# A change to a kernel

A Trainium2 kernel in Tile. Each change is traced through the code before it is run; then its result is given, and at the end why.

## The inputs

From the reference program:

~~~python
D_MODEL = 2048
BATCH = 1
SEQ = 256
DEPTH = 1
N_MEM = 256
LRU_WIDTH = D_MODEL
LRU_BLOCKS = 16
LRU_BLOCK_DIM = LRU_WIDTH // LRU_BLOCKS
CONV_WIDTH = 4
LRU_C = 8.0
HEAD_DIM = 128
N_Q_HEADS = 16
N_KV_HEADS = 4
Q_GROUP = N_Q_HEADS // N_KV_HEADS
WINDOW = 128
BLOCK = 128
N_X_HEADS = 4
X_HEAD_DIM = D_MODEL // N_X_HEADS
D_FF = 4 * D_MODEL
N_BRANCH = 3
ROPE_THETA = 10000.0
EPS = 1e-6
SPLITS = (LRU_WIDTH, LRU_WIDTH, N_Q_HEADS * HEAD_DIM, N_KV_HEADS * HEAD_DIM,
          N_KV_HEADS * HEAD_DIM, N_X_HEADS * X_HEAD_DIM, N_BRANCH * D_MODEL)
kernel_name = 'hybrid_rglru_swa_memxattn_block'
~~~

The reference program's inputs, by name, type and shape:

~~~text
x: float32 [1, 256, 2048]
mem: float32 [1, 256, 2048]
positions: int32 [1, 256]
norm_mix_pre: float32 [1, 2048]
norm_mix_post: float32 [1, 2048]
norm_mem: float32 [1, 2048]
w_in: float32 [1, 2048, 15360]
b_gate: float32 [1, 6144]
conv_w: float32 [1, 4, 2048]
conv_b: float32 [1, 2048]
wr_f: float32 [1, 16, 128, 128]
br_f: float32 [1, 16, 128]
wi_f: float32 [1, 16, 128, 128]
bi_f: float32 [1, 16, 128]
lam_f: float32 [1, 2048]
wr_b: float32 [1, 16, 128, 128]
br_b: float32 [1, 16, 128]
wi_b: float32 [1, 16, 128, 128]
bi_b: float32 [1, 16, 128]
lam_b: float32 [1, 2048]
attn_sink: float32 [1, 16]
w_mem_kv: float32 [1, 2048, 4096]
w_br_lru: float32 [1, 2048, 2048]
w_br_attn: float32 [1, 2048, 2048]
w_br_mem: float32 [1, 2048, 2048]
w_out: float32 [1, 2048, 2048]
norm_mlp_pre: float32 [1, 2048]
norm_mlp_post: float32 [1, 2048]
w_up: float32 [1, 2048, 8192]
w_down: float32 [1, 8192, 2048]
~~~

## The kernel

This version passes the check below. Parts that the changes do not touch are left out, as marked.

~~~python
from collections import deque
from contextlib import ExitStack
import concourse.bass as bass
import concourse.tile as tile
from concourse import mybir
from concourse.masks import make_identity
F32 = mybir.dt.float32
F32R = mybir.dt.float32r
BF16 = mybir.dt.bfloat16
I32 = mybir.dt.int32
AF = mybir.ActivationFunctionType
ALU = mybir.AluOpType
AX = mybir.AxisListType
P = 128
S = 256
D = 2048
KT = D // P
HALF = KT * P // 2
NFF = 4
NCH = 344
NPAGE = 29
EPS = 1e-6
MAGIC = 12582912.0
INV_2PI_NUM = 15915494309189533576888376337251436203445964574046
INV_2PI_DEN = 10 ** 50
TWO_PI = 6.2831850051879883
VEC = {}
def _vec_layout():
    at = 0
# ... lines 30 to 37 left out
NVEC = _vec_layout()
def _pieces(bits, count):
    from fractions import Fraction
    rest = Fraction(INV_2PI_NUM, INV_2PI_DEN)
    out = []
    for _ in range(count):
        e = 0
        while abs(rest) * Fraction(2) ** e < 1:
            e += 1
        scale = Fraction(2) ** (e + bits - 1)
        c = Fraction(round(rest * scale)) / scale
        out.append(float(c))
        rest -= c
    return out
class Body:
    def __init__(self, tc, ctx, io):
        self.tc, self.nc, self.io = tc, tc.nc, io
        ec = ctx.enter_context
        self.const = ec(tc.tile_pool(name="const", bufs=1))
        self.wraw = ec(tc.tile_pool(name="wraw", bufs=5))
        self.wsp = ec(tc.tile_pool(name="wsp", bufs=4))
        self.pages = ec(tc.tile_pool(name="pages", bufs=NPAGE))
        self.tmp = ec(tc.tile_pool(name="tmp", bufs=6))
        self.small = ec(tc.tile_pool(name="small", bufs=6))
        self.pmm = ec(tc.tile_pool(name="pmm", bufs=4, space=bass.MemoryType.PSUM))
        self.psc = ec(tc.tile_pool(name="psc", bufs=2, space=bass.MemoryType.PSUM))
        self.ptp = ec(tc.tile_pool(name="ptp", bufs=1, space=bass.MemoryType.PSUM))
        self.pav = ec(tc.tile_pool(name="pav", bufs=1, space=bass.MemoryType.PSUM))
        self.plan = []
        self.held = {}
        self.bg = deque()
    def page_fp(self, name):
        return self.pages.tile([P, 4, S], F32, tag="pg", name=name)
    def page_act(self, name):
        return self.pages.tile([P, 2, 2 * S], F32R, tag="pg", name=name)
    def act(self, name):
        return [None] * 8, name
    def t1(self, name="t1", bufs=None):
        return self.tmp.tile([P, S], F32, tag="t1", name=name)
    def pump(self, n=1):
        for _ in range(n):
            if self.bg:
                self.bg.popleft()()
    def flush(self):
        while self.bg:
            self.bg.popleft()()
    def part(self, src, hi, lo):
        nc = self.nc
        raw = self.wraw.tile([P, HALF], F32, tag="raw", name="raw")
        nc.sync.dma_start(raw, src)
        nc.scalar.activation(hi, raw, AF.Copy)
        nc.vector.tensor_tensor(lo, raw, hi.bitcast(F32), op=ALU.subtract)
    def emit(self, c, h):
        if c >= NCH or (c, h) in self.held:
            return
        wh = self.wsp.tile([P, HALF], F32R, tag="wh", name="wh")
        wl = self.wsp.tile([P, HALF], F32R, tag="wl", name="wl")
        self.part(self.io["wall"][c][:, h * HALF:(h + 1) * HALF], wh, wl)
        self.held[c, h] = (wh, wl)
    def ahead(self):
        for h in range(2):
            self.emit(len(self.plan), h)
    def chunk(self, spec):
        c = len(self.plan)
        self.plan.append(spec)
        for h in range(2):
            self.emit(c, h)
        return [self.held.pop((c, h)) for h in range(2)]
    def mm(self, ps, w, act, k):
        nc = self.nc
        wh, wl = (x[:, (k % 8) * P:(k % 8 + 1) * P] for x in w[k // 8])
# ... lines 109 to 115 left out
    def proj(self, act, spec):
        w = self.chunk(spec)
        ps = self.pmm.tile([P, 2 * S], F32, tag="mm", name="ps")
        for k in range(KT):
            self.mm(ps, w, act, k)
        self.ahead()
        return ps
    def quad(self, act, specs):
        nc = self.nc
        ps = [self.pmm.tile([P, 2 * S], F32, tag="mm", name="ps") for _ in range(4)]
# ... lines 126 to 141 left out
    def proj_one(self, act, spec):
        nc = self.nc
        w = self.chunk(spec)
        ps = self.pmm.tile([P, 2 * S], F32, tag="mm", name="ps")
        o = ps[:, :S]
        for k in range(KT):
# ... lines 148 to 150 left out
            nc.tensor.matmul(o, wh, a[:, S:], start=False, stop=False)
            nc.tensor.matmul(o, wl, a[:, :S], start=False, stop=(k == KT - 1))
        self.ahead()
        return o
    def proj_tok(self, act, specs, pump=2):
        nc = self.nc
        pst = [self.pmm.tile([P, 512], F32, tag="mm", name="pst") for _ in range(2)]
        for ci, spec in enumerate(specs):
            w = self.chunk(spec)
            for kk in range(4):
                k = ci * 4 + kk
                wh, wl = (x[:, (kk % 2) * 512:(kk % 2 + 1) * 512] for x in w[kk // 2])
                a = act[k // 2][:, k % 2, :]
                for t in range(2):
                    xh = a[:, t * P:(t + 1) * P]
                    xl = a[:, S + t * P:S + (t + 1) * P]
                    nc.tensor.matmul(pst[t], xh, wh, start=(k == 0), stop=False)
                    nc.tensor.matmul(pst[t], xh, wl, start=False, stop=False)
                    nc.tensor.matmul(pst[t], xl, wh, start=False, stop=(k == KT - 1))
            self.ahead()
            self.pump(pump)
        return pst
    def ysum(self, ps, out, r=None):
        t = self.t1("evac")
        self.nc.scalar.activation(t, ps[:, S:2 * S], AF.Copy)
        self.nc.vector.tensor_tensor(out, ps[:, :S], t, op=ALU.add)
        if r is not None:
            self.nc.gpsimd.tensor_tensor(out, out, r, op=ALU.mult)
    def split(self, src, hi, lo):
        self.nc.scalar.activation(hi, src, AF.Copy)
        self.nc.vector.tensor_tensor(lo, src, hi.bitcast(F32), op=ALU.subtract)
    def hl(self, act, t):
        a = act[t // 2]
        return a[:, t % 2, :S], a[:, t % 2, S:]
    def v(self, name, i):
        at = VEC[name] + i
        return self.vec[:, at:at + 1]
    def setup(self):
        nc, io = self.nc, self.io
        c = self.const
        self.vec = c.tile([P, NVEC], F32, name="vec")
        nc.sync.dma_start(self.vec, io["vec"])
        self.ones = c.tile([P, P], F32, name="ones")
        nc.gpsimd.memset(self.ones, 1.0)
        self.eps = c.tile([P, 1], F32, name="eps")
        nc.gpsimd.memset(self.eps, EPS)
        self.sink = c.tile([P, 16], F32, name="sink")
        self.nsink = c.tile([P, 16], F32, name="nsink")
        self.pos = c.tile([P, S], I32, name="pos")
        self.freq = c.tile([P, 1], F32, name="freq")
        self.cosr = c.tile([P, S], F32, name="cosr")
        self.sinr = c.tile([P, S], F32, name="sinr")
        self.rate = c.tile([P, 2, 32], F32, name="rate")
    def setup_rest(self):
# ... lines 205 to 210 left out
        self.ident = c.tile([P, P], F32, name="ident")
        make_identity(nc, self.ident)
        self.identb = c.tile([P, P], BF16, name="identb")
        make_identity(nc, self.identb)
        self.masks = []
        for t in range(2):
            m = c.tile([P, P], BF16, name=f"mask{t}")
# ... lines 218 to 224 left out
    def rates(self):
        nc = self.nc
        at = VEC["lam_f"]
        lam = self.vec[:, at:at + 32]
        def sm(name):
            return self.const.tile([P, 32], F32, name=name)
# ... lines 231 to 233 left out
        nc.scalar.activation(z, al, AF.Exp, scale=-1.0)
# ... lines 235 to 246 left out
    def rotary_tasks(self):
        nc = self.nc
        V = nc.vector
        box = {}
        def begin():
            pg = self.page_fp("rot4")
            box["v"] = [pg[:, i, :] for i in range(4)]
            ang, lo, n, acc = box["v"]
            hi = self.page_act("roth")[:, 0, :S]
            box["hi"] = hi.bitcast(F32)
            V.tensor_copy(ang, self.pos)
            V.tensor_scalar(ang, ang, self.freq[:, 0:1], None, op0=ALU.mult)
            V.tensor_copy(hi, ang)
            V.tensor_tensor(lo, ang, hi.bitcast(F32), op=ALU.subtract)
            V.memset(acc, 0.0)
        def whole(name, x):
            def go():
                _, lo, n, acc = box["v"]
                src = box["hi"] if name == "hi" else lo
                V.tensor_scalar(n, src, x, MAGIC, op0=ALU.mult, op1=ALU.add)
                V.tensor_scalar(n, n, -MAGIC, None, op0=ALU.add)
                V.scalar_tensor_tensor(n, src, x, n, op0=ALU.mult, op1=ALU.subtract)
                V.tensor_tensor(acc, acc, n, op=ALU.add)
            return go
        def direct(name, xs):
            def go():
                acc = box["v"][3]
                src = box["hi"] if name == "hi" else box["v"][1]
                for x in xs:
                    V.scalar_tensor_tensor(acc, src, x, acc, op0=ALU.mult, op1=ALU.add)
            return go
        def wave(out, shift):
            def go():
                _, lo, n, acc = box["v"]
                if shift:
                    V.tensor_scalar(acc, acc, shift, None, op0=ALU.add)
                V.tensor_scalar(n, acc, MAGIC, None, op0=ALU.add)
                V.tensor_scalar(n, n, -MAGIC, None, op0=ALU.add)
                V.tensor_tensor(acc, acc, n, op=ALU.subtract)
                nc.scalar.activation(out, acc, AF.Sin, scale=TWO_PI)
                nc.gpsimd.tensor_tensor(out, out, self.rx, op=ALU.mult)
                if not shift:
                    nc.gpsimd.tensor_scalar(out[:64], out[:64], -1.0, None, op0=ALU.mult)
            return go
        c = _pieces(12, 5)
        return ([begin] + [whole("hi", x) for x in c[:3]] + [whole("lo", x) for x in c[:2]]
                + [direct("hi", c[3:]), direct("lo", c[2:4]), wave(self.sinr, 0.0), wave(self.cosr, 0.25)])
    def rstd(self, ps_half, name, bufs=1):
        nc = self.nc
        r = self.tmp.tile([P, S], F32, tag=name, name=name, bufs=bufs)
        nc.scalar.activation(r, ps_half, AF.Sqrt, scale=1.0 / D, bias=self.eps[:, 0:1])
        nc.vector.reciprocal(r, r)
        return r
    def bsum(self, *accs):
        ps = self.psc.tile([P, 2 * S], F32, tag="sc", name="bs")
        for i, a in enumerate(accs):
            self.nc.tensor.matmul(ps[:, :S], self.ones, a, start=(i == 0), stop=(i == len(accs) - 1))
        return ps[:, :S]
    def pair_sq(self, eng, accs, key, y):
        if key not in accs:
            pg = self.page_fp("sq" + key)
            accs[key], accs[key, "t"] = pg[:, 0:2, :], pg[:, 2:4, :]
            eng.tensor_tensor(accs[key], y, y, op=ALU.mult)
        else:
            sq, t = accs[key], accs[key, "t"]
            eng.tensor_tensor(t, y, y, op=ALU.mult)
            eng.tensor_tensor(sq, sq, t, op=ALU.add)
    def square_into(self, acc, y, first):
        nc = self.nc
        if first:
            nc.gpsimd.tensor_tensor(acc, y, y, op=ALU.mult)
        else:
            t = self.t1("sqr")
            nc.gpsimd.tensor_tensor(t, y, y, op=ALU.mult)
            nc.gpsimd.tensor_tensor(acc, acc, t, op=ALU.add)
    def scaled_split(self, src, gcol, hi, lo):
        self.nc.scalar.activation(hi, src, AF.Identity, scale=gcol)
        self.nc.vector.scalar_tensor_tensor(lo, src, gcol, hi.bitcast(F32), op0=ALU.mult, op1=ALU.subtract)
    def by_token(self, r, name):
        nc = self.nc
        col = self.const.tile([P, 2], F32, name=name)
        for t in range(2):
            ps = self.psc.tile([P, 2 * S], F32, tag="sc", name="rt")
            nc.tensor.transpose(ps[:, :P], r[:, t * P:(t + 1) * P], self.ident)
            nc.vector.tensor_copy(col[:, t:t + 1], ps[:, 0:1])
        return col
    def first_act(self):
        nc = self.nc
        hm, accs = [], {}
        pages = [self.page_fp("xp") for _ in range(4)]
# ... lines 337 to 346 left out
        self.accs = accs
        return hm
    def pair_rstd(self, accs, name):
        return self.rstd(self.bsum(*(accs[k][:, i, :] for k in "pd" if k in accs for i in range(2))), name)
    def mem_tasks(self, mn):
        nc = self.nc
        accs, box = {}, {}
        def load(g):
            def go():
                box[g] = self.page_fp("mp")
                nc.sync.dma_start(box[g], self.io["memT"][:, 4 * g:4 * g + 4, :])
                for i in range(2):
                    self.pair_sq(nc.gpsimd, accs, "p", box[g][:, 2 * i:2 * i + 2, :])
            return go
        def norm(k):
            def go():
                if k % 2 == 0:
                    mn.append(self.page_act("mn"))
                self.scaled_split(box[k // 4][:, k % 4, :], self.v("norm_mem", k), *self.hl(mn, k))
            return go
        def stat():
            self.rm = self.pair_rstd(accs, "rm")
            self.rmcol = self.by_token(self.rm, "rmcol")
        out = []
        for g in range(4):
            out.append(load(g))
            out += [norm(4 * g + i) for i in range(4)]
        return out + [stat]
    def lru_group(self, g, hm, ylru, pump):
        nc = self.nc
        xrp = self.tmp.tile([P, 4, 260], F32, tag="xrp", name="xrp", bufs=1)
        nc.gpsimd.memset(xrp[:, :, 0:1], 0.0)
        nc.gpsimd.memset(xrp[:, :, S + 1:S + 3], 0.0)
        xc = self.page_fp("xc")
        xca = [self.page_act("xca") for _ in range(2)]
        gl = self.page_fp("gl")
        def conv(b):
            n = 4 * g + b
            o = xc[:, b, :]
            nc.vector.tensor_scalar(o, xrp[:, b, 0:S], self.v("conv_w", n), self.v("conv_b", n),
                                    op0=ALU.mult, op1=ALU.add)
            for j in range(1, 4):
                nc.vector.scalar_tensor_tensor(o, xrp[:, b, j:j + S], self.v("conv_w", 16 * j + n), o,
                                               op0=ALU.mult, op1=ALU.add)
            self.split(o, *self.hl(xca, b))
        if g == 0:
            pss = self.quad(hm, [("T", "w_in", 0, c) for c in range(4)])
            self.rx = self.pair_rstd(self.accs, "rx")
            self.startup()
            for b in range(4):
                self.ysum(pss[b], xrp[:, b, 1:S + 1], self.rx)
                conv(b)
        else:
            for b in range(4):
                ps = self.proj(hm, ("F", "w_in", (4 * g + b) * P))
                self.ysum(ps, xrp[:, b, 1:S + 1], self.rx)
                conv(b)
                self.pump(pump)
        for b in range(4):
            ps = self.proj(hm, ("F", "w_in", D + (4 * g + b) * P))
            self.ysum(ps, gl[:, b, :], self.rx)
            self.pump(pump)
        rp = [self.page_fp("rp") for _ in range(2)]
        ip = [self.page_fp("ip") for _ in range(2)]
        tt = nc.gpsimd.tensor_tensor
        box = {}
        def gate_weights(i):
            def go():
                pair = [self.pages.tile([P, HALF], F32R, tag="pg", name="gw") for _ in range(2)]
                self.part(self.io["wgate"][g][:, i * HALF:(i + 1) * HALF], *pair)
                box["w", i] = pair
            return go
        def gates(b, d):
            def go():
                n = 4 * g + b
                gh, gw = box["w", b // 2]
                xh, xl = self.hl(xca, b)
                ps = self.psc.tile([P, 2, S], F32, tag="sc", name="gps")
                for m in range(2):
                    at = (b % 2) * 512 + (2 * d + m) * P
                    wh, wl = gh[:, at:at + P], gw[:, at:at + P]
                    nc.tensor.matmul(ps[:, m, :], wh, xh, start=True, stop=False)
                    nc.tensor.matmul(ps[:, m, :], wh, xl, start=False, stop=False)
                    nc.tensor.matmul(ps[:, m, :], wl, xh, start=False, stop=True)
                sfx = "fb"[d]
                nc.scalar.activation(rp[d][:, b, :], ps[:, 0, :], AF.Sigmoid, bias=self.v("br_" + sfx, n))
                nc.scalar.activation(ip[d][:, b, :], ps[:, 1, :], AF.Sigmoid, bias=self.v("bi_" + sfx, n))
            return go
        def decay(d, b):
            def go():
                if b == 0:
                    box["T", d] = self.page_fp("T")
                    tt(ip[d], ip[d], xc, op=ALU.mult)
                T = box["T", d]
                at = 16 * d + 4 * g + b
                nc.scalar.activation(T[:, b, :], rp[d][:, b, :], AF.Tanh, scale=self.rate[:, 0, at:at + 1])
                nc.scalar.activation(rp[d][:, b, :], rp[d][:, b, :], AF.Exp, scale=self.rate[:, 1, at:at + 1])
            return go
        def beta(d):
            def go():
                a2 = self.page_fp("a2")
                tt(a2, rp[d], rp[d], op=ALU.mult)
                T = box["T", d]
                nc.vector.scalar_tensor_tensor(T, a2, 1.0, T, op0=ALU.add, op1=ALU.mult)
            return go
        def root(d):
            def go():
                T = box["T", d]
                nc.scalar.activation(T, T, AF.Sqrt)
                tt(ip[d], ip[d], T, op=ALU.mult)
            return go
        def gelu():
            nc.scalar.activation(gl, gl, AF.Gelu_apprx_tanh)
        def scan(d, b):
            def go():
                a, u, h = rp[d][:, b, :], ip[d][:, b, :], box["T", d][:, b, :]
                if d:
                    a, u, h = a[:, S - 1::-1], u[:, S - 1::-1], h[:, S - 1::-1]
                nc.vector.tensor_tensor_scan(h, a, u, 0.0, op0=ALU.mult, op1=ALU.add)
            return go
        def merge(b2):
            def go():
                s = slice(2 * b2, 2 * b2 + 2)
                tf, tb = box["T", 0], box["T", 1]
                tt(tf[:, s, :], tf[:, s, :], tb[:, s, :], op=ALU.add)
                nc.vector.tensor_tensor(gl[:, s, :], gl[:, s, :], tf[:, s, :], op=ALU.mult)
                pg = self.page_act("ylru")
                ylru.append(pg)
                self.split(gl[:, s, :], pg[:, :, :S], pg[:, :, S:])
            return go
        for i in range(2):
            self.bg.append(gate_weights(i))
            self.bg.extend(gates(b, d) for b in (2 * i, 2 * i + 1) for d in range(2))
        self.bg.extend(decay(d, b) for d in range(2) for b in range(4))
        self.bg.extend([beta(0), beta(1), root(0), root(1), gelu])
        for b in range(4):
            self.bg.extend([scan(0, b), scan(1, b)])
        self.bg.extend([merge(0), merge(1)])
    def rope(self, act, spec, hi, lo):
        nc = self.nc
        ps = self.proj(act, spec)
        y = self.t1("ry")
        self.ysum(ps, y)
        w = self.tmp.tile([P, S], F32, tag="swap", name="swap", bufs=3)
        nc.gpsimd.dma_start(w[:64], y[64:])
        nc.gpsimd.dma_start(w[64:], y[:64])
        nc.gpsimd.tensor_tensor(y, y, self.cosr, op=ALU.mult)
        nc.gpsimd.tensor_tensor(w, w, self.sinr, op=ALU.mult)
        nc.gpsimd.tensor_tensor(y, y, w, op=ALU.add)
        self.split(y, hi, lo)
    def softmax(self, ps, scale, head=None):
        nc = self.nc
        sm = self.small
        mx = sm.tile([P, 2], F32, tag="mx", name="mx")
        nc.vector.reduce_max(mx, ps, axis=AX.X)
        if head is None:
            nc.vector.tensor_scalar(mx, mx, -scale, None, op0=ALU.mult)
        else:
            nc.vector.tensor_scalar(mx, mx, -scale, self.nsink[:, head:head + 1], op0=ALU.mult, op1=ALU.min)
        pr = self.tmp.tile([P, 2, S], F32, tag="pr", name="pr", bufs=3)
        den = sm.tile([P, 2], F32, tag="den", name="den")
        for t in range(2):
            nc.scalar.activation(pr[:, t, :], ps[:, t, :], AF.Exp, bias=mx[:, t:t + 1], scale=scale,
                                 accum_out=den[:, t:t + 1])
        if head is not None:
            es = sm.tile([P, 2], F32, tag="es", name="es")
            nc.scalar.activation(es, mx, AF.Exp, bias=self.sink[:, head:head + 1], scale=1.0)
            nc.vector.tensor_tensor(den, den, es, op=ALU.add)
        nc.vector.reciprocal(den, den)
        for t in range(2):
            nc.vector.tensor_scalar(pr[:, t, :], pr[:, t, :], den[:, t:t + 1], None, op0=ALU.mult)
        return pr
    def p_transposed(self, pr):
        nc = self.nc
        tp = self.ptp.tile([P, 2, S], F32, tag="tp", name="tp")
        for kt in range(2):
            for t in range(2):
                nc.tensor.transpose(tp[:, kt, t * P:(t + 1) * P], pr[:, t, kt * P:(kt + 1) * P], self.ident)
        pt = self.page_act("pt")
        nc.scalar.activation(pt[:, :, :S], tp, AF.Copy)
        nc.vector.tensor_tensor(pt[:, :, S:], tp, pt[:, :, :S].bitcast(F32), op=ALU.subtract)
        return pt
    def attend(self, pt, vh, vl, at, hi, lo):
        nc = self.nc
        av = self.pav.tile([P, 2 * S], F32, tag="av", name="av")
        for kt in range(2):
            wh, wl = vh[:, kt, at:at + P], vl[:, kt, at:at + P]
            nc.tensor.matmul(av[:, :S], wh, pt[:, kt, :S], start=(kt == 0), stop=False)
            nc.tensor.matmul(av[:, :S], wh, pt[:, kt, S:], start=False, stop=False)
            nc.tensor.matmul(av[:, :S], wl, pt[:, kt, :S], start=False, stop=(kt == 1))
        nc.scalar.activation(hi, av[:, :S], AF.Copy)
        nc.vector.tensor_tensor(lo, av[:, :S], hi.bitcast(F32), op=ALU.subtract)
    def tok_split(self, pst, col, names):
        nc = self.nc
        vh = self.pages.tile([P, 2, 512], F32R, tag="pg", name=names[0])
        vl = self.pages.tile([P, 2, 512], F32R, tag="pg", name=names[1])
        for t in range(2):
            r = col[:, t:t + 1]
            nc.scalar.activation(vh[:, t, :], pst[t], AF.Identity, scale=r)
            nc.vector.scalar_tensor_tensor(vl[:, t, :], pst[t], r, vh[:, t, :].bitcast(F32),
                                           op0=ALU.mult, op1=ALU.subtract)
        return vh, vl
    def head_tasks(self, head, qa, ka, vh, vl, yattn):
        nc = self.nc
        kv = head // 4
        box = {}
        def scores():
            ps = self.psc.tile([P, 2, S], F32, tag="sc", name="sc")
            kh, kl = self.hl(ka, kv)
            for t in range(2):
                o = ps[:, t, :]
                far = ps[:, t, (1 - t) * P:(2 - t) * P]
                qh, ql = (x[:, t * P:(t + 1) * P] for x in qa)
                nc.tensor.matmul(o, qh, kh, start=True, stop=False)
                nc.tensor.matmul(far, self.identb, self.masks[t], start=False, stop=False)
                nc.tensor.matmul(o, qh, kl, start=False, stop=False)
                nc.tensor.matmul(o, ql, kh, start=False, stop=True)
            box["ps"] = ps
        def soft():
            box["pr"] = self.softmax(box["ps"], 128.0 ** -0.5, head)
        def trans():
            box["pt"] = self.p_transposed(box["pr"])
        def av():
            if yattn[head // 2] is None:
                yattn[head // 2] = self.page_act("yattn")
            self.attend(box["pt"], vh, vl, kv * P, *self.hl(yattn, head))
        return [scores, soft, trans, av]
    def mem_head(self, h, hm, mn, ymem):
        nc = self.nc
        qm = [self.page_act("qm") for _ in range(2)]
        for i in range(4):
            ps = self.proj(hm, ("F", "w_in", 7168 + (4 * h + i) * P))
            t = self.t1("y")
            self.ysum(ps, t, self.rx)
            self.split(t, *self.hl(qm, i))
            self.pump(2)
        mk = [self.page_act("mk") for _ in range(2)]
        for i in range(4):
            ps = self.proj(mn, ("F", "w_mem_kv", (4 * h + i) * P))
            t = self.t1("y")
            self.ysum(ps, t, self.rm)
            self.split(t, *self.hl(mk, i))
            self.pump(2)
        box = {}
        def scores():
            ps = self.psc.tile([P, 2, S], F32, tag="sc", name="msc")
            for t in range(2):
                o = ps[:, t, :]
                for i in range(4):
                    kh, kl = self.hl(mk, i)
                    qh, ql = self.hl(qm, i)
                    qh, ql = qh[:, t * P:(t + 1) * P], ql[:, t * P:(t + 1) * P]
                    nc.tensor.matmul(o, qh, kh, start=(i == 0), stop=False)
                    nc.tensor.matmul(o, qh, kl, start=False, stop=False)
                    nc.tensor.matmul(o, ql, kh, start=False, stop=(i == 3))
            box["ps"] = ps
        def soft():
            box["pr"] = self.softmax(box["ps"], 512.0 ** -0.5)
        def trans():
            box["pt"] = self.p_transposed(box["pr"])
        self.bg.extend([scores, soft, trans])
        pst = self.proj_tok(mn, [("T", "w_mem_kv", D + 512 * h, c) for c in range(4)])
        self.flush()
        mvh, mvl = self.tok_split(pst, self.rmcol, ("mvh", "mvl"))
        def av(i):
            def go():
                if i % 2 == 0:
                    ymem.append(self.page_act("ymem"))
                self.attend(box["pt"], mvh, mvl, i * P, *self.hl(ymem, 4 * h + i))
            return go
        self.bg.extend([av(i) for i in range(4)])
    def gate(self, j, n, hm):
        nc = self.nc
        ps = self.proj(hm, ("F", "w_in", 9216 + j * D + n * P))
        g = self.t1("gate")
        self.ysum(ps, g, self.rx)
        nc.scalar.activation(g, g, AF.Sigmoid, bias=self.v("b_gate", 16 * j + n))
        return g
    def branch(self, j, wname, n, y, g, out, prev):
        nc = self.nc
        ps = self.proj(y, ("F", wname, n * P))
        t = self.t1("br")
        self.ysum(ps, t)
        if prev is None:
            nc.gpsimd.tensor_tensor(out, t, g, op=ALU.mult)
        else:
            nc.gpsimd.tensor_tensor(t, t, g, op=ALU.mult)
            nc.gpsimd.tensor_tensor(out, t, prev, op=ALU.add)
    def startup(self):
        self.setup_rest()
        self.bg.append(self.rates)
        self.bg.extend(self.rotary_tasks())
    def run(self):
        nc = self.nc
        self.setup()
        hm = self.first_act()
        ylru, kact = [], []
        for g in range(4):
            self.lru_group(g, hm, ylru, 4)
            if 0 < g < 3:
                kact.append(self.page_act("kact"))
                for i in (2 * g - 2, 2 * g - 1):
                    self.rope(hm, ("F", "w_in", 6144 + i * P), *self.hl(kact, i))
                    self.pump(4)
            elif g == 3:
                self.rxcol = self.by_token(self.rx, "rxcol")
                pst = self.proj_tok(hm, [("T", "w_in", 6656, c) for c in range(4)], 4)
                vh, vl = self.tok_split(pst, self.rxcol, ("vh", "vl"))
        yattn = [None] * 8
        for i in range(8):
            qa = self.page_act("qa")
            pair = []
            for j in range(2):
                a = qa[:, j, :S], qa[:, j, S:]
                self.rope(hm, ("F", "w_in", 4096 + (2 * i + j) * P), *a)
                pair.append(self.head_tasks(2 * i + j, a, kact, vh, vl, yattn))
                self.pump(4)
            for a, b in zip(*pair):
                self.bg.extend([a, b])
        merged = []
        for n in range(KT):
            if n % 4 == 0:
                merged.append(self.page_fp("merged"))
            g = self.gate(0, n, hm)
            self.pump(4)
            self.branch(0, "w_br_lru", n, ylru, g, merged[n // 4][:, n % 4, :], None)
            self.pump(4)
        self.flush()
        mn = []
        self.bg.extend(self.mem_tasks(mn))
        for n in range(KT):
            g = self.gate(1, n, hm)
            self.pump(1)
            m = merged[n // 4][:, n % 4, :]
            self.branch(1, "w_br_attn", n, yattn, g, m, m)
            self.pump(1)
        self.flush()
        ymem = []
        for h in range(4):
            self.mem_head(h, hm, mn, ymem)
        self.flush()
        mg = []
        for n in range(KT):
            g = self.gate(2, n, hm)
            m = merged[n // 4][:, n % 4, :]
            self.branch(2, "w_br_mem", n, ymem, g, m, m)
            if n % 2 == 0:
                mg.append(self.page_act("mg"))
            self.split(m, *self.hl(mg, n))
        z, x1 = [], []
        acc = self.tmp.tile([P, S], F32, tag="sqacc", name="zacc", bufs=1)
        for n in range(KT):
# ... lines 699 to 710 left out
            else:
                ps = self.proj_one(mg, ("F", "w_out", n * P))
                last = self.t1("last")
                nc.scalar.activation(o, ps, AF.Copy)
                nc.vector.tensor_tensor(last, o, o, op=ALU.mult)
                nc.gpsimd.tensor_scalar(o, o, gcol, None, op0=ALU.mult)
        r = self.rstd(self.bsum(acc, last), "r1")
        accs = {}
        h2 = []
        for i in range(8):
# ... lines 721 to 729 left out
        for i in range(8):
            s = slice(2 * (i % 2), 2 * (i % 2) + 2)
            x = x1[i // 2][:, s, :]
            if i < 4:
                self.pair_sq(nc.gpsimd, accs, "p", x)
            else:
                self.pair_sq(nc.vector, accs, "d", x)
        r2 = self.pair_rstd(accs, "r2")
        z2 = []
        acc = self.tmp.tile([P, S], F32, tag="sqacc", name="oacc", bufs=1)
        for q in range(NFF):
# ... lines 741 to 752 left out
            for n in range(KT):
# ... lines 754 to 766 left out
                else:
                    ps = self.proj_one(u, ("D", q, n * P))
                    last = self.t1("last")
                    nc.vector.tensor_tensor(o, ps, o, op=ALU.add)
                    nc.vector.tensor_tensor(last, o, o, op=ALU.mult)
                    nc.gpsimd.tensor_scalar(o, o, gcol, None, op0=ALU.mult)
        r = self.rstd(self.bsum(acc, last), "r3")
        for i in (0, 5, 1, 6, 2, 7, 3, 4):
            s = slice(2 * (i % 2), 2 * (i % 2) + 2)
            eng = nc.gpsimd if i >= 5 else nc.vector
            o, x = z2[i // 2][:, s, :], x1[i // 2][:, s, :]
            for j in range(2):
# ... lines 779 to 786 left out
    def feature(m, cols):
        return m[:, cols].reshape(KT, P, P).transpose(1, 0, 2).reshape(P, KT * P)
# ... lines 789 to 800 left out
def kernel(**inputs):
# ... lines 802 to 806 left out
    def cols(m):
        return m.reshape(-1, P).T
    arrays = {
# ... lines 810 to 814 left out
        "freq": np.tile(np.float32(10000.0) ** (-np.arange(64, dtype=np.float32) / np.float32(64)), 2)
# ... lines 816 to 818 left out
    io = {
        n: nc.dram_tensor(n, v.shape, mybir.dt.from_np(v.dtype), kind="ExternalInput").ap()
# ... lines 821 to 824 left out
    io["wgate"] = nc.dram_tensor("wgate", (4, P, KT * P), F32, kind="ExternalInput").ap()
    io["wall"] = nc.dram_tensor("wall", (NCH, P, KT * P), F32, kind="ExternalInput").ap()
    io["out"] = nc.dram_tensor("out", (P, KT, S), F32, kind="ExternalOutput").ap()
# ... lines 828 to 835 left out
~~~

## The check

Each version is built for the chip and then run in the instruction-level simulator with its race detector on. The run must end, and the outputs must be finite and agree with the reference within bounds. A version can fail by a data race, a semaphore race, a deadlock, NaN or inf, wrong values, a read of memory that it has not written, or a refusal by the build. The simulator fills memory that was never written with NaN and refuses most reads of bytes that still belong to an earlier tile. Tile gives a tile its slot at its first write; tiles of one tag take their slots in the order in which the code first writes them, while other ready work may be reordered; a deadlock over slots is found when the kernel is built.

## Change 1, to the kernel above

~~~diff
--- before.py
+++ after.py
@@ -18,7 +18,7 @@
 HALF = KT * P // 2
 NFF = 4
 NCH = 344
-NPAGE = 29
+NPAGE = 31
 EPS = 1e-6
 MAGIC = 12582912.0
 INV_2PI_NUM = 15915494309189533576888376337251436203445964574046
@@ -65,7 +65,7 @@
         self.pav = ec(tc.tile_pool(name="pav", bufs=1, space=bass.MemoryType.PSUM))
         self.plan = []
         self.held = {}
-        self.bg = deque()
+        self.streams = []
     def page_fp(self, name):
         return self.pages.tile([P, 4, S], F32, tag="pg", name=name)
     def page_act(self, name):
@@ -74,13 +74,16 @@
         return [None] * 8, name
     def t1(self, name="t1", bufs=None):
         return self.tmp.tile([P, S], F32, tag="t1", name=name)
-    def pump(self, n=1):
-        for _ in range(n):
-            if self.bg:
-                self.bg.popleft()()
-    def flush(self):
-        while self.bg:
-            self.bg.popleft()()
+    def later(self, *steps):
+        self.streams.append(deque(steps))
+    def tick(self):
+        for st in list(self.streams):
+            for fn in st.popleft():
+                fn()
+        self.streams = [st for st in self.streams if st]
+    def drain(self):
+        while self.streams:
+            self.tick()
     def part(self, src, hi, lo):
         nc = self.nc
         raw = self.wraw.tile([P, HALF], F32, tag="raw", name="raw")
@@ -152,7 +155,7 @@
             nc.tensor.matmul(o, wl, a[:, :S], start=False, stop=(k == KT - 1))
         self.ahead()
         return o
-    def proj_tok(self, act, specs, pump=2):
+    def proj_tok(self, act, specs):
         nc = self.nc
         pst = [self.pmm.tile([P, 512], F32, tag="mm", name="pst") for _ in range(2)]
         for ci, spec in enumerate(specs):
@@ -168,7 +171,7 @@
                     nc.tensor.matmul(pst[t], xh, wl, start=False, stop=False)
                     nc.tensor.matmul(pst[t], xl, wh, start=False, stop=(k == KT - 1))
             self.ahead()
-            self.pump(pump)
+            self.tick()
         return pst
     def ysum(self, ps, out, r=None):
         t = self.t1("evac")
@@ -289,11 +292,11 @@
                     nc.gpsimd.tensor_scalar(out[:64], out[:64], -1.0, None, op0=ALU.mult)
             return go
         c = _pieces(12, 5)
-        return ([begin] + [whole("hi", x) for x in c[:3]] + [whole("lo", x) for x in c[:2]]
-                + [direct("hi", c[3:]), direct("lo", c[2:4]), wave(self.sinr, 0.0), wave(self.cosr, 0.25)])
-    def rstd(self, ps_half, name, bufs=1):
-        nc = self.nc
-        r = self.tmp.tile([P, S], F32, tag=name, name=name, bufs=bufs)
+        return [[begin]] + [[whole("hi", x)] for x in c[:3]] + [[whole("lo", x)] for x in c[:2]] + [
+            [direct("hi", c[3:]), direct("lo", c[2:4])], [wave(self.sinr, 0.0)], [wave(self.cosr, 0.25)]]
+    def rstd(self, ps_half, name):
+        nc = self.nc
+        r = self.tmp.tile([P, S], F32, tag=name, name="rstd", bufs=1)
         nc.scalar.activation(r, ps_half, AF.Sqrt, scale=1.0 / D, bias=self.eps[:, 0:1])
         nc.vector.reciprocal(r, r)
         return r
@@ -365,47 +368,45 @@
                 self.scaled_split(box[k // 4][:, k % 4, :], self.v("norm_mem", k), *self.hl(mn, k))
             return go
         def stat():
-            self.rm = self.pair_rstd(accs, "rm")
+            self.rm = self.pair_rstd(accs, "rb")
             self.rmcol = self.by_token(self.rm, "rmcol")
         out = []
+        out.append([load(0)])
         for g in range(4):
-            out.append(load(g))
-            out += [norm(4 * g + i) for i in range(4)]
-        return out + [stat]
-    def lru_group(self, g, hm, ylru, pump):
-        nc = self.nc
-        xrp = self.tmp.tile([P, 4, 260], F32, tag="xrp", name="xrp", bufs=1)
-        nc.gpsimd.memset(xrp[:, :, 0:1], 0.0)
-        nc.gpsimd.memset(xrp[:, :, S + 1:S + 3], 0.0)
+            out.append(([load(g + 1)] if g < 3 else []) + [norm(4 * g), norm(4 * g + 1)])
+            out.append([norm(4 * g + 2), norm(4 * g + 3)])
+        return out + [[stat]]
+    def lru_group(self, g, hm, ylru):
+        nc = self.nc
         xc = self.page_fp("xc")
         xca = [self.page_act("xca") for _ in range(2)]
         gl = self.page_fp("gl")
-        def conv(b):
+        def conv(b, ps):
             n = 4 * g + b
-            o = xc[:, b, :]
-            nc.vector.tensor_scalar(o, xrp[:, b, 0:S], self.v("conv_w", n), self.v("conv_b", n),
+            o, x = xc[:, b, :], self.t1("xr")
+            self.ysum(ps, x, self.rx)
+            nc.vector.tensor_scalar(o, x, self.v("conv_w", 16 + n), self.v("conv_b", n),
                                     op0=ALU.mult, op1=ALU.add)
-            for j in range(1, 4):
-                nc.vector.scalar_tensor_tensor(o, xrp[:, b, j:j + S], self.v("conv_w", 16 * j + n), o,
+            for j, to, frm in ((0, slice(1, S), slice(0, S - 1)), (2, slice(0, S - 1), slice(1, S)),
+                               (3, slice(0, S - 2), slice(2, S))):
+                nc.vector.scalar_tensor_tensor(o[:, to], x[:, frm], self.v("conv_w", 16 * j + n), o[:, to],
                                                op0=ALU.mult, op1=ALU.add)
             self.split(o, *self.hl(xca, b))
         if g == 0:
             pss = self.quad(hm, [("T", "w_in", 0, c) for c in range(4)])
-            self.rx = self.pair_rstd(self.accs, "rx")
+            self.rx = self.pair_rstd(self.accs, "ra")
+            for b in range(4):
+                conv(b, pss[b])
             self.startup()
-            for b in range(4):
-                self.ysum(pss[b], xrp[:, b, 1:S + 1], self.rx)
-                conv(b)
         else:
             for b in range(4):
                 ps = self.proj(hm, ("F", "w_in", (4 * g + b) * P))
-                self.ysum(ps, xrp[:, b, 1:S + 1], self.rx)
-                conv(b)
-                self.pump(pump)
+                conv(b, ps)
+                self.tick()
         for b in range(4):
             ps = self.proj(hm, ("F", "w_in", D + (4 * g + b) * P))
             self.ysum(ps, gl[:, b, :], self.rx)
-            self.pump(pump)
+            self.tick()
         rp = [self.page_fp("rp") for _ in range(2)]
         ip = [self.page_fp("ip") for _ in range(2)]
         tt = nc.gpsimd.tensor_tensor
@@ -436,25 +437,27 @@
             def go():
                 if b == 0:
                     box["T", d] = self.page_fp("T")
-                    tt(ip[d], ip[d], xc, op=ALU.mult)
                 T = box["T", d]
                 at = 16 * d + 4 * g + b
                 nc.scalar.activation(T[:, b, :], rp[d][:, b, :], AF.Tanh, scale=self.rate[:, 0, at:at + 1])
                 nc.scalar.activation(rp[d][:, b, :], rp[d][:, b, :], AF.Exp, scale=self.rate[:, 1, at:at + 1])
             return go
+        def inject(d):
+            return lambda: tt(ip[d], ip[d], xc, op=ALU.mult)
+        def square(d):
+            def go():
+                box["a2", d] = self.page_fp("a2")
+                tt(box["a2", d], rp[d], rp[d], op=ALU.mult)
+            return go
         def beta(d):
             def go():
-                a2 = self.page_fp("a2")
-                tt(a2, rp[d], rp[d], op=ALU.mult)
                 T = box["T", d]
-                nc.vector.scalar_tensor_tensor(T, a2, 1.0, T, op0=ALU.add, op1=ALU.mult)
+                nc.vector.scalar_tensor_tensor(T, box["a2", d], 1.0, T, op0=ALU.add, op1=ALU.mult)
             return go
         def root(d):
-            def go():
-                T = box["T", d]
-                nc.scalar.activation(T, T, AF.Sqrt)
-                tt(ip[d], ip[d], T, op=ALU.mult)
-            return go
+            return lambda: nc.scalar.activation(box["T", d], box["T", d], AF.Sqrt)
+        def drive(d):
+            return lambda: tt(ip[d], ip[d], box["T", d], op=ALU.mult)
         def gelu():
             nc.scalar.activation(gl, gl, AF.Gelu_apprx_tanh)
         def scan(d, b):
@@ -464,39 +467,55 @@
                     a, u, h = a[:, S - 1::-1], u[:, S - 1::-1], h[:, S - 1::-1]
                 nc.vector.tensor_tensor_scan(h, a, u, 0.0, op0=ALU.mult, op1=ALU.add)
             return go
-        def merge(b2):
-            def go():
-                s = slice(2 * b2, 2 * b2 + 2)
-                tf, tb = box["T", 0], box["T", 1]
-                tt(tf[:, s, :], tf[:, s, :], tb[:, s, :], op=ALU.add)
-                nc.vector.tensor_tensor(gl[:, s, :], gl[:, s, :], tf[:, s, :], op=ALU.mult)
+        def both():
+            tt(box["T", 0], box["T", 0], box["T", 1], op=ALU.add)
+        def gated():
+            nc.vector.tensor_tensor(gl, gl, box["T", 0], op=ALU.mult)
+        def done(b2):
+            def go():
                 pg = self.page_act("ylru")
                 ylru.append(pg)
-                self.split(gl[:, s, :], pg[:, :, :S], pg[:, :, S:])
-            return go
-        for i in range(2):
-            self.bg.append(gate_weights(i))
-            self.bg.extend(gates(b, d) for b in (2 * i, 2 * i + 1) for d in range(2))
-        self.bg.extend(decay(d, b) for d in range(2) for b in range(4))
-        self.bg.extend([beta(0), beta(1), root(0), root(1), gelu])
-        for b in range(4):
-            self.bg.extend([scan(0, b), scan(1, b)])
-        self.bg.extend([merge(0), merge(1)])
+                self.split(gl[:, 2 * b2:2 * b2 + 2, :], pg[:, :, :S], pg[:, :, S:])
+            return go
+        self.later(
+            [gate_weights(0)],
+            [gates(0, 0), gates(0, 1)],
+            [gates(1, 0), gates(1, 1), gate_weights(1)],
+            [gates(2, 0), gates(2, 1)],
+            [gates(3, 0), gates(3, 1)],
+            [decay(0, 0), decay(0, 1), inject(0)],
+            [decay(0, 2), decay(0, 3), inject(1)],
+            [decay(1, 0), decay(1, 1), square(0)],
+            [decay(1, 2), decay(1, 3), beta(0)],
+            [square(1), gelu],
+            [beta(1), root(0)],
+            [root(1), drive(0)],
+            [drive(1), scan(0, 0), scan(0, 1)],
+            [scan(0, 2), scan(0, 3), scan(1, 0), scan(1, 1)],
+            [scan(1, 2), scan(1, 3)],
+            [both],
+            [gated],
+            [done(0)],
+            [done(1)],
+        )
     def rope(self, act, spec, hi, lo):
         nc = self.nc
         ps = self.proj(act, spec)
-        y = self.t1("ry")
+        y = self.tmp.tile([P, S], F32, tag="ry", name="ry", bufs=3)
         self.ysum(ps, y)
-        w = self.tmp.tile([P, S], F32, tag="swap", name="swap", bufs=3)
-        nc.gpsimd.dma_start(w[:64], y[64:])
-        nc.gpsimd.dma_start(w[64:], y[:64])
-        nc.gpsimd.tensor_tensor(y, y, self.cosr, op=ALU.mult)
-        nc.gpsimd.tensor_tensor(w, w, self.sinr, op=ALU.mult)
-        nc.gpsimd.tensor_tensor(y, y, w, op=ALU.add)
-        self.split(y, hi, lo)
-    def softmax(self, ps, scale, head=None):
+        w = self.tmp.tile([P, S], F32, tag="swap", name="swap", bufs=2)
+        def swap():
+            nc.sync.dma_start(w[:64], y[64:])
+            nc.sync.dma_start(w[64:], y[:64])
+        def turn():
+            nc.gpsimd.tensor_tensor(y, y, self.cosr, op=ALU.mult)
+            nc.gpsimd.tensor_tensor(w, w, self.sinr, op=ALU.mult)
+            nc.gpsimd.tensor_tensor(y, y, w, op=ALU.add)
+        return [[swap], [turn], [lambda: self.split(y, hi, lo)]]
+    def softmax(self, box, scale, head=None):
         nc = self.nc
         sm = self.small
+        ps = box["ps"]
         mx = sm.tile([P, 2], F32, tag="mx", name="mx")
         nc.vector.reduce_max(mx, ps, axis=AX.X)
         if head is None:
@@ -508,14 +527,19 @@
         for t in range(2):
             nc.scalar.activation(pr[:, t, :], ps[:, t, :], AF.Exp, bias=mx[:, t:t + 1], scale=scale,
                                  accum_out=den[:, t:t + 1])
+        es = None
         if head is not None:
             es = sm.tile([P, 2], F32, tag="es", name="es")
             nc.scalar.activation(es, mx, AF.Exp, bias=self.sink[:, head:head + 1], scale=1.0)
+        box["pr"], box["den"], box["es"] = pr, den, es
+    def normalized(self, box):
+        nc = self.nc
+        pr, den, es = box["pr"], box["den"], box["es"]
+        if es is not None:
             nc.vector.tensor_tensor(den, den, es, op=ALU.add)
         nc.vector.reciprocal(den, den)
         for t in range(2):
             nc.vector.tensor_scalar(pr[:, t, :], pr[:, t, :], den[:, t:t + 1], None, op0=ALU.mult)
-        return pr
     def p_transposed(self, pr):
         nc = self.nc
         tp = self.ptp.tile([P, 2, S], F32, tag="tp", name="tp")
@@ -563,30 +587,27 @@
                 nc.tensor.matmul(o, ql, kh, start=False, stop=True)
             box["ps"] = ps
         def soft():
-            box["pr"] = self.softmax(box["ps"], 128.0 ** -0.5, head)
+            self.softmax(box, 128.0 ** -0.5, head)
+        def norm():
+            self.normalized(box)
         def trans():
             box["pt"] = self.p_transposed(box["pr"])
         def av():
             if yattn[head // 2] is None:
                 yattn[head // 2] = self.page_act("yattn")
             self.attend(box["pt"], vh, vl, kv * P, *self.hl(yattn, head))
-        return [scores, soft, trans, av]
+        return [[scores], [soft], [norm], [trans], [av]]
     def mem_head(self, h, hm, mn, ymem):
         nc = self.nc
         qm = [self.page_act("qm") for _ in range(2)]
-        for i in range(4):
-            ps = self.proj(hm, ("F", "w_in", 7168 + (4 * h + i) * P))
-            t = self.t1("y")
-            self.ysum(ps, t, self.rx)
-            self.split(t, *self.hl(qm, i))
-            self.pump(2)
         mk = [self.page_act("mk") for _ in range(2)]
-        for i in range(4):
-            ps = self.proj(mn, ("F", "w_mem_kv", (4 * h + i) * P))
-            t = self.t1("y")
-            self.ysum(ps, t, self.rm)
-            self.split(t, *self.hl(mk, i))
-            self.pump(2)
+        for src, dst, wname, at, r in ((hm, qm, "w_in", 7168, self.rx), (mn, mk, "w_mem_kv", 0, self.rm)):
+            for i in range(4):
+                ps = self.proj(src, ("F", wname, at + (4 * h + i) * P))
+                t = self.tmp.tile([P, S], F32, tag="ry", name="my", bufs=3)
+                self.ysum(ps, t, r)
+                self.later([lambda t=t, dst=dst, i=i: self.split(t, *self.hl(dst, i))])
+                self.tick()
         box = {}
         def scores():
             ps = self.psc.tile([P, 2, S], F32, tag="sc", name="msc")
@@ -601,26 +622,26 @@
                     nc.tensor.matmul(o, ql, kh, start=False, stop=(i == 3))
             box["ps"] = ps
         def soft():
-            box["pr"] = self.softmax(box["ps"], 512.0 ** -0.5)
+            self.softmax(box, 512.0 ** -0.5)
+        def norm():
+            self.normalized(box)
         def trans():
             box["pt"] = self.p_transposed(box["pr"])
-        self.bg.extend([scores, soft, trans])
-        pst = self.proj_tok(mn, [("T", "w_mem_kv", D + 512 * h, c) for c in range(4)])
-        self.flush()
-        mvh, mvl = self.tok_split(pst, self.rmcol, ("mvh", "mvl"))
         def av(i):
             def go():
                 if i % 2 == 0:
                     ymem.append(self.page_act("ymem"))
-                self.attend(box["pt"], mvh, mvl, i * P, *self.hl(ymem, 4 * h + i))
-            return go
-        self.bg.extend([av(i) for i in range(4)])
-    def gate(self, j, n, hm):
+                self.attend(box["pt"], *box["v"], i * P, *self.hl(ymem, 4 * h + i))
+            return go
+        self.later([scores], [soft], [norm], [trans], *([av(i)] for i in range(4)))
+        pst = self.proj_tok(mn, [("T", "w_mem_kv", D + 512 * h, c) for c in range(4)])
+        box["v"] = self.tok_split(pst, self.rmcol, ("mvh", "mvl"))
+    def gate(self, j, n, hm, g):
         nc = self.nc
         ps = self.proj(hm, ("F", "w_in", 9216 + j * D + n * P))
-        g = self.t1("gate")
         self.ysum(ps, g, self.rx)
-        nc.scalar.activation(g, g, AF.Sigmoid, bias=self.v("b_gate", 16 * j + n))
+        self.later([lambda: nc.scalar.activation(g, g, AF.Sigmoid, bias=self.v("b_gate", 16 * j + n))])
+        self.tick()
         return g
     def branch(self, j, wname, n, y, g, out, prev):
         nc = self.nc
@@ -634,62 +655,65 @@
             nc.gpsimd.tensor_tensor(out, t, prev, op=ALU.add)
     def startup(self):
         self.setup_rest()
-        self.bg.append(self.rates)
-        self.bg.extend(self.rotary_tasks())
+        self.later([self.rates], *self.rotary_tasks())
     def run(self):
         nc = self.nc
         self.setup()
         hm = self.first_act()
         ylru, kact = [], []
         for g in range(4):
-            self.lru_group(g, hm, ylru, 4)
+            self.lru_group(g, hm, ylru)
             if 0 < g < 3:
                 kact.append(self.page_act("kact"))
                 for i in (2 * g - 2, 2 * g - 1):
-                    self.rope(hm, ("F", "w_in", 6144 + i * P), *self.hl(kact, i))
-                    self.pump(4)
+                    self.later(*self.rope(hm, ("F", "w_in", 6144 + i * P), *self.hl(kact, i)))
+                    self.tick()
             elif g == 3:
                 self.rxcol = self.by_token(self.rx, "rxcol")
-                pst = self.proj_tok(hm, [("T", "w_in", 6656, c) for c in range(4)], 4)
+                pst = self.proj_tok(hm, [("T", "w_in", 6656, c) for c in range(4)])
                 vh, vl = self.tok_split(pst, self.rxcol, ("vh", "vl"))
         yattn = [None] * 8
         for i in range(8):
             qa = self.page_act("qa")
-            pair = []
             for j in range(2):
                 a = qa[:, j, :S], qa[:, j, S:]
-                self.rope(hm, ("F", "w_in", 4096 + (2 * i + j) * P), *a)
-                pair.append(self.head_tasks(2 * i + j, a, kact, vh, vl, yattn))
-                self.pump(4)
-            for a, b in zip(*pair):
-                self.bg.extend([a, b])
+                steps = self.rope(hm, ("F", "w_in", 4096 + (2 * i + j) * P), *a)
+                self.later(*steps, *self.head_tasks(2 * i + j, a, kact, vh, vl, yattn))
+                self.tick()
         merged = []
         for n in range(KT):
             if n % 4 == 0:
                 merged.append(self.page_fp("merged"))
-            g = self.gate(0, n, hm)
-            self.pump(4)
+            g = self.gate(0, n, hm, self.t1("gate"))
             self.branch(0, "w_br_lru", n, ylru, g, merged[n // 4][:, n % 4, :], None)
-            self.pump(4)
-        self.flush()
+            self.tick()
+        self.drain()
         mn = []
-        self.bg.extend(self.mem_tasks(mn))
+        self.later(*self.mem_tasks(mn))
         for n in range(KT):
-            g = self.gate(1, n, hm)
-            self.pump(1)
+            g = self.gate(1, n, hm, self.t1("gate"))
             m = merged[n // 4][:, n % 4, :]
             self.branch(1, "w_br_attn", n, yattn, g, m, m)
-            self.pump(1)
-        self.flush()
+            self.tick()
+        self.drain()
         ymem = []
         for h in range(4):
             self.mem_head(h, hm, mn, ymem)
-        self.flush()
+        g2, g2p = [], [self.page_fp("g2") for _ in range(2)]
+        def next_gate():
+            n = len(g2)
+            if n < KT:
+                g2.append(g2p[n // 4 % 2][:, n % 4, :])
+                self.gate(2, n, hm, g2[n])
+        for _ in range(6):
+            next_gate()
+        self.drain()
         mg = []
         for n in range(KT):
-            g = self.gate(2, n, hm)
             m = merged[n // 4][:, n % 4, :]
-            self.branch(2, "w_br_mem", n, ymem, g, m, m)
+            self.branch(2, "w_br_mem", n, ymem, g2[n], m, m)
+            self.tick()
+            next_gate()
             if n % 2 == 0:
                 mg.append(self.page_act("mg"))
             self.split(m, *self.hl(mg, n))
@@ -714,7 +738,7 @@
                 nc.scalar.activation(o, ps, AF.Copy)
                 nc.vector.tensor_tensor(last, o, o, op=ALU.mult)
                 nc.gpsimd.tensor_scalar(o, o, gcol, None, op0=ALU.mult)
-        r = self.rstd(self.bsum(acc, last), "r1")
+        r = self.rstd(self.bsum(acc, last), "rb")
         accs = {}
         h2 = []
         for i in range(8):
@@ -734,7 +758,7 @@
                 self.pair_sq(nc.gpsimd, accs, "p", x)
             else:
                 self.pair_sq(nc.vector, accs, "d", x)
-        r2 = self.pair_rstd(accs, "r2")
+        r2 = self.pair_rstd(accs, "ra")
         z2 = []
         acc = self.tmp.tile([P, S], F32, tag="sqacc", name="oacc", bufs=1)
         for q in range(NFF):
@@ -770,7 +794,7 @@
                     nc.vector.tensor_tensor(o, ps, o, op=ALU.add)
                     nc.vector.tensor_tensor(last, o, o, op=ALU.mult)
                     nc.gpsimd.tensor_scalar(o, o, gcol, None, op0=ALU.mult)
-        r = self.rstd(self.bsum(acc, last), "r3")
+        r = self.rstd(self.bsum(acc, last), "rb")
         for i in (0, 5, 1, 6, 2, 7, 3, 4):
             s = slice(2 * (i % 2), 2 * (i % 2) + 2)
             eng = nc.gpsimd if i >= 5 else nc.vector
~~~

### Trace

1. Hunks in order.
 - NPAGE 29→31 (tag pg, 4096 B a slot).
 - `bg`/`pump`/`flush` become `streams`/`later`/`tick`/`drain`.
 - `proj_tok` ticks once per chunk; `rotary_tasks` returns step lists.
 - `rstd` loses `bufs`, and its tags shrink to ra and rb.
 - `mem_tasks` regrouped.
 - `lru_group`: xrp gone, conv by shifted slices, a 19-step stream with inject, square, drive, both, gated, done.
 - `rope`: tag ry (3), swap 3→2, DMAs from gpsimd to sync.
 - `softmax` split into `softmax` and `normalized`.
 - `mem_head` uses ry and `box["v"]`; `gate` takes its target.
 - `run`: one stream per head, g2 pages with gates six ahead.

2. `tick` pops one step from each stream, oldest first, then drops empty streams. Does any step call `later` while the list is walked? No printed step does. Every argument of `later` is a list of callables: `[self.rates]`, `[[swap], [turn], [lambda...]]`, `*([av(i)] ...)`. A one-step stream in `gate` runs in the `self.tick()` right after it, so the Sigmoid on `g` precedes the branch.

3. Conv. Formerly `xrp[..., j:j+S]` with one zero left and two right, so tap j reads x[t+j-1]. Now j=1 covers all of o from x. j=0 adds x[0:255] into o[1:256], j=2 adds x[1:256] into o[0:255], j=3 adds x[2:256] into o[0:254]. The sums match at t=0, t=128 and t=255, and o is wholly written first.

4. Stream data order. Steps 2–5 write rp and ip; inject(0), inject(1) in 6, 7; decay(0,·) ends in 7, square(0) in 8, beta(0) in 9, root(0) in 11, drive(0) in 12, scan(0,0) in 13. For d=1: decay ends 9, square 10, beta 11, root 12, drive 13 (first), scan 14–15. Scans overwrite T only after drive has read it. gelu (10) precedes gated (17). `gate_weights(1)` in step 3 precedes gates(2) in 4.

5. Overlap. Number ticks from group 1's first. Stream s0 has step 1 at tick 1; s1 starts at 9, s2 at 19, s3 at 29. They end at 19, 27, 37, 47, so `ylru` is appended in order, and the first branch-0 projection comes after tick 49. The startup stream's ten steps use four ticks in group 0 and end at tick 6; the first `turn` reads `cosr` at tick 10. `self.rate` was written at its first step.

6. Do the pages run out? A stream's live pages after steps 1, 2, 3, 5, 8, 11, 14, 15, 17, 19 are 6, 10, 9, 6, 8, 7, 5, 3, 1, 0, plus two ylru at the end.
 - Tick 10: hm 8 + s0 8 + s1 10 = 26, next conv +2 = 28.
 - Tick 20: 8 + ylru 2 + kact 1 + s1 7 + s2 10 = 28, conv +2 = 30; tick 21 ends at 30.
 - Tick 30: 8 + ylru 4 + kact 2 + s2 7 + s3 10 = 31. Tick 31: 30. Tick 32: 28, then vh and vl make 30.
 - Tick 42: about 27. Tick 55: 8 + ylru 8 + kact 2 + vh/vl 2 + yattn 8 + pt 1 + merged 1 = 30.
 The highest value is exactly NPAGE.

7. Later pages. Mem tasks: 8 + 8 yattn + 4 merged + 8 mn + one mp + one sq = 30. Head 3's third tick: 20 (hm, mn, merged) + ymem 6 + mv 2 + pt 1 + qm 2 = 31, as av(2) runs before the split of i=2. The next tick frees mv and pt before mk. With g2, mn is dead after the last `proj_tok`: 8 + 4 + 8 + 2 plus mg, around 25. No point needs a 32nd slot.

8. Other tags.
 - ry: y is written before tick t and last read at t+2; the fourth is written after that, so 3 suffice.
 - swap: turn(k) is emitted before swap(k+1), so 2 suffice.
 - pr: trans(k) precedes soft(k+2), within 3.
 - sc: soft(k) precedes scores(k+1), within 2; the gates of s3 end at tick 33, and the first scores come at 36.
 - tp and pt: av(k) is emitted before trans(k+1).
 - t1: streams take none; gate, br, evac and xr stay below 6.
 - mm: no stream allocates it, so the two `pst` can stay open across ticks.

9. ra: rx is last read by gate(2,15), before r2's first write. rb: rm ends in `mem_head`, before r1, and r1 before r3. One buffer each is enough as far as printed.

10. `box["v"]` before its first read? The stream is added just before `proj_tok`; four ticks run scores, soft, norm, trans; then `box["v"] = self.tok_split(...)`; av(0) runs at the next head's first tick. Head 3's avs run in six `next_gate` ticks. qm and mk splits are each emitted by their own tick, ahead of scores.

11. g2 uses 8 columns. Branch n reads g2[n], then g2[n+6] is written, whose column was last read by branch n-2. No overwrite comes early in code order, and Tile orders the reuse. Chunk specs are appended in call order; `_pack`, which uses them, is left out.

12. Space in bytes. pg 31·4096 = 126976; raw 20480; wh+wl 32768; tmp: t1 6144, ry 3072, swap 2048, pr 6144, ra+rb 2048, sqacc 1024 = 20480. Subtotal 200704. Printed const (ones, ident, identb, masks, pos, cosr, sinr, rate and columns) is about 5.3 KiB; small about 576 B; sub-kilobyte rates tiles; vec depends on `_vec_layout`, left out. An estimate near 208–209 thousand stands against about 212,800 (about 208 KiB usable, per the Trainium skill's SBUF page). Change against before: +8192 − 4160 − 3072 − 1024 + 3072 = +3008 B. The exact total cannot be closed without the hidden lines.

13. Operands. The swap DMAs are plain F32 SBUF copies, which the Trainium skill's DMA page lists as suited to Sync. That page warns that DMAs are ordered only by completion semaphores; Tile issues them for y→w→`turn`. GpSimd operands (inject, square, drive, both) are all SBUF. `startup` moved after conv, which reads only vec and rx; `setup_rest` is partly left out.

14. Weighing: no printed line yields a wrong value, early read or slot cycle. The riskiest access is the step-2 write of rp and ip at tick 30, which brings pages to 31; `NPAGE = 31` closes it. Residual risk is the SBUF total and the hidden lines. The forecast is a pass.

Verdict before the run: it passes the check (chance of passing: 77 in 100).

### Result

The version passed the check.

## Why change 1 passed

A near version deadlocked:

~~~text
DeadlockException: Deadlock detected!
Tile ymem_9879 (needed by I-9887, InstActivation from kernel.py::564) is waiting for a slot of tag 'pg' of pool 'pages' (bufs=29); all of that tag's slots are held by hm_103, hm_115, hm_127, hm_133, hm_139, hm_145, hm_151, hm_157, merged_4248, merged_4857, merged_5262, merged_5667, mn_6186, mn_6241, mn_6304, mn_6359, mn_6422, mn_6477, mn_6534, mn_6589, mvh_9696, mvl_9697, pt_9693, qm_9702, ymem_8450, ymem_8573, ymem_9103, ymem_9226, ymem_9756.
[cut]
~~~

From that version to this one (the hunks that bear on the fault; 6 others are left out):

~~~diff
--- before.py
+++ after.py
@@ -19,5 +19,5 @@
 NFF = 4
 NCH = 344
-NPAGE = 29
+NPAGE = 31
 EPS = 1e-6
 MAGIC = 12582912.0
~~~

The deciding place is the fourth `mem_head`. Its third `tick()` runs head 2's av(2), which opens that head's second ymem page, while head 2's av(3) still needs pt, mvh and mvl, and head 3's first qm page waits for scores. The holders at that point are 8 hm, 4 merged, 8 mn, 2 mvh/mvl, 1 pt, 1 qm and 5 ymem: 29. The new ymem page makes 30, and the split of i=2 opens a second qm page, 31 in code order. `NPAGE = 31` covers both.

The near version's message lists exactly those 29 holders and ymem_9879 as the tile without a slot. The code shows why no holder gives way: pav has `bufs=1`, so av(3) cannot fill it until `attend` evacuates av(2) into the waiting ymem page, and pt, mvh and mvl are held until av(3). qm waits for `scores`, which needs mk, emitted later still.

The deciding rule comes from the check's text and the message: a tile takes its slot at first write, and a slot cycle is found at build. The differing line printed, `NPAGE`, is the one that gives the blocked page its slot. Whether 30 would also do was not run. The near version's stop is at build, so it gives no program for a chip.

The trace in hindsight. Step 7 decided it: "20 (hm, mn, merged) + ymem 6 + mv 2 + pt 1 + qm 2 = 31" is right, and it is where the near version stuck.

Step 6, tick 55, is false: "kact 2" is dead there, since head 15's scores run at tick 51; the sum is 28, not 30. The maximum of 31 stands.

Step 7's "around 25" holds: by n=8 the first two merged pages are past their last printed reader, so 8 hm + 2 merged + 8 ymem + 2 g2 + 5 mg gives 25.

Step 14's "riskiest access is the step-2 write of rp and ip at tick 30" is misplaced: with 29 slots the build got past that point and stopped at ymem.

Steps 11 to 13 rested partly on left-out lines (`_pack`, `_vec_layout`, `setup_rest`); the pass settles the space doubt of step 12.

To carry over. When steps of one stage are deferred into ticks of the next, count the tag's slots at each first write where old tiles still await their last deferred reader, and ask whether that reader can run before the blocked write; a high count that other ready work can relieve is less dangerous than a lower one that cannot be relieved.
